# A change to a kernel

A Trainium2 kernel in raw Bass. Each change is traced through the code before it is run; then its result is given, and at the end why.

## The inputs

From the reference program:

~~~python
D_MODEL = 1024
BATCH = 1
SEQ = 512
DEPTH = 1
CONV_WIDTH = D_MODEL // 2
CONV_KERNEL = 31
N_HEADS = 8
HEAD_DIM = 64
ATT_WIDTH = N_HEADS * HEAD_DIM
N_BRANCH = 2
D_FF = -(-8 * D_MODEL // (3 * 256)) * 256
IN_COLS = 2 * CONV_WIDTH + 3 * ATT_WIDTH + N_BRANCH * D_MODEL
Q_BLOCK = 128
EPS = 1e-6
RET_HEADS = 8
RET_HEAD_DIM = 64
RET_WIDTH = RET_HEADS * RET_HEAD_DIM
RET_CHUNK = 128
MLA_HEADS = 8
MLA_NOPE_DIM = 64
MLA_ROPE_DIM = 32
MLA_V_DIM = 64
MLA_Q_RANK = 256
MLA_KV_RANK = 128
MLA_WIDTH = MLA_HEADS * MLA_V_DIM
MIX_WIDTH = RET_WIDTH + MLA_WIDTH
IN_WIDTH = 4 * RET_WIDTH + MLA_Q_RANK + MLA_KV_RANK + MLA_ROPE_DIM
D_FF_2 = 2816
CONV_WIDTH_2 = 3
ROPE_BASE = 10000.0
_drawn_inputs = setup_inputs
def setup_inputs(seed=0):
    out = dict(first_inputs(seed))
    for name, value in second_inputs(seed + 1).items():
        if name != "x":
            out[name + "_2"] = value
    return out
def setup_inputs(seed=0):
    import zlib
    import numpy as np
    out = dict(_drawn_inputs(seed))
    spreads = {}
    factors = {'pre_mix_g': 3.869,
     'post_mix_g': 3.693,
     'pre_ffn_g': 3.872,
     'post_ffn_g': 5.016,
     'conv_b': 4.258,
     'conv_ln_g': 6.907,
     'conv_ln_b': 7.653,
     'attn_norm_w_2': 3.933,
     'ret_gn_w_2': 8.0,
     'mla_q_norm_w_2': 8.0,
     'mla_kv_norm_w_2': 8.0,
     'ffn_norm_w_2': 13.995,
     'conv_b_2': 27.351,
     'final_norm_w_2': 8.355}
    for name, (base, spread) in spreads.items():
        noise = np.random.default_rng([zlib.crc32(name.encode()), seed]).standard_normal(out[name].shape)
        drawn = base * np.exp(spread * noise) if base else spread * noise
        out[name] = __import__('jax').numpy.asarray(drawn.astype(out[name].dtype))
    for name, factor in factors.items():
        out[name] = (out[name] * factor).astype(out[name].dtype)
    return out
~~~

## The kernel

This version passes the check below. Parts that the changes do not touch are left out, as marked.

~~~python
from contextlib import ExitStack
import numpy as np
import concourse.bass as bass
from concourse import mybir
F32 = mybir.dt.float32
F32R = mybir.dt.float32r
I32 = mybir.dt.int32
ACT = mybir.ActivationFunctionType
ALU = mybir.AluOpType
AX = mybir.AxisListType
P = 128
S = 512
D = 1024
DC = D // P
# ... lines 15 to 22 left out
NEG = -1e30
TAPS = 32
PAD = TAPS - 1
# ... lines 26 to 35 left out
ADA_FIRST = 16
# ... lines 37 to 50 left out
ZW = 1280
# ... lines 52 to 67 left out
        self.name, self.n, self.kc, self.g0, self.next = name, groups, chunks, first, None
# ... lines 69 to 79 left out
def build(nc, dram, out):
    st = plan()
# ... lines 82 to 93 left out
    mod, gain, c_act = fixed("mod", [P, 6 * DC]), fixed("gain", [P, 4, DC]), fixed("c_act", [P, DC])
    spare = fixed("spare", [P, 2])
    row_stat = fixed("row_stat", [P, 2, 16])
    rounded = fixed("rounded", [P, 5, P], F32R)
    ident, ones, block_mean = fixed("ident", [P, P]), fixed("ones", [P, P]), fixed("block_mean", [P, P])
    ident_r, tri_r, ones_neg_r, mask_kq_r, mask_qk_r = (rounded[:, k, :] for k in range(5))
    BASE = off[0]
    ROOM = 229344 - BASE
    def at(name, kb, shape, dt=F32):
        size = int(np.prod(shape[1:])) * 4
# ... lines 104 to 110 stand in the diff
    zbuf = at("zbuf", 24, [P, ZW])
    ada_acc = [at(f"ada_acc_{s}", 29 + s / 2, [P, P]) for s in range(2)]
    conv_tmp = at("conv_tmp", 30, [P, S])
    gates = at("gates", 32, [P, 2 * DC, S])
    u = at("u", 64, [P, 4, PAD + S])
# ... lines 116 to 145 left out
    kpe = at("kpe", 102.5, [P, S])
    rp = [at("rp0", 69, [P, ZW]), at("rp1", 32, [P, ZW])]
    r_hi = [t_hi, at("r_hi1", 96.5, [P, ZW], F32R)]
    r_lo = [t_lo, at("r_lo1", 52, [P, ZW], F32R)]
    mk, mv_rows, mq = at("mk", 16, [P, HEADS, S]), at("mv_rows", 32, [P, QB, S]), at("mq", 0, [P, HEADS, S])
    m_hi, m_lo = at("m_hi", 40, [P, 5, S], F32R), at("m_lo", 50, [P, 5, S], F32R)
# ... lines 152 to 158 stand in the diff
        sig_done tap
        qk_hi qk_lo v_hi v_lo z_done zm_done e_done l_done sp_done sph_done spl_done cum_done a_done ah_done al_done o_done o_evac
        gate_sig osp_hi osp_lo mean_ps mean_done xc_done
        merge_m mid_silu mid_f mid_hi_done mid_lo_done
# ... lines 163 to 166 left out
        mq_done qrope_done mqk_hi mqk_lo mv_hi mv_lo kst_hi kst_lo mz_done mx_done nmx_done mp_done rcp_done pn_done mt_done mth mtl
        mo_done mo_evac mos_hi mos_lo fin_done out_done""".split()
    with ExitStack() as ctx:
        sem = {n: ctx.enter_context(nc.semaphore(n)) for n in names}
# ... lines 171 to 175 left out
        mod_ps = z[:, ZW:ZW + 6 * DC]
# ... lines 177 to 179 left out
        def col(name, k=0, n=1):
            return vec[:, bass.ds(VEC[name] + k, n)]
# ... lines 182 to 186 left out
            return t[rows, bass.ds(k, 1), :].rearrange("p a n -> p (a n)")
        def pair_v(t):
            return t.rearrange("p (b n) -> p b n", b=QB)
        @block.sync
# ... lines 191 to 207 stand in the diff
                    sp.wait_ge(sem["w_lo_done"], g - 1)
                sp.dma_start(raw[slot][:, 0:stage.kc, :].rearrange("p k n -> p (k n)"),
                             dram["w_" + stage.name][bass.ds(k, 1)].rearrange("g p n -> p (g n)")).then_inc(raw_full[slot], 16)
            def load_ada(a, slot):
                if positive(a - 1):
                    sp.wait_ge(sem["ada_sum"], a - 1)
                if isinstance(a, int) and a == 0:
                    sp.wait_ge(sem["rounded"], 1)
                sp.dma_start(ada_raw[slot][:, :, :].rearrange("p k n -> p (k n)"),
                             dram["ada"][bass.ds(ADA_FIRST + a, 1)].rearrange("g p k n -> p (g k n)")).then_inc(ada_full[slot], 16)
            def stage_loads(stage, ada=None, per=0):
                def body(i):
                    for s in range(2):
# ... lines 221 to 232 stand in the diff
            stage_loads(st["att_out"])
            stage_loads(st["conv_out"])
            stage_loads(st["mix_out"])
            stage_loads(st["ffn_in0"])
            sp.wait_ge(sem["made_lo"], MADE["attn2"])
            sp.dma_start(pos_i[:, :], dram["positions"].to_broadcast([P, S])).then_inc(sem["in_pos"], 16)
            for name in ["ffn_out0", "ffn_in1", "ffn_out1", "ffn_in2", "ffn_out2"]:
                stage_loads(st[name])
            sp.wait_ge(sem["mid_lo_done"], 8 + FC)
            sp.dma_start(lag[:, :], dram["lag"]).then_inc(sem["in_lag"], 16)
            for name in ["latent", "ret_qk", "ret_val", "ret_gate", "up_v", "up_q", "up_k", "mix_out2",
                         "up0", "down0", "up1", "down1", "up2", "down2"]:
                stage_loads(st[name])
            for k in range(DC):
                sp.wait_ge(sem["fin_done"], k + 1)
                sp.dma_start(out[:, k], y[:, k]).then_inc(sem["out_done"], 16)
            sp.wait_ge(sem["out_done"], 16 * DC)
        @block.tensor
        def _(pe):
            mm = nc.tensor.matmul
# ... lines 253 to 255 left out
            def stat_sum(name):
# ... lines 257 to 259 left out
                mm(o_ps, ones[:, :], sq_sum[:, :], start=True, stop=True).then_inc(sem["stat_done"], 1)
            def stat_chunks(name):
                e, q0, n = NORMS[name]
                o_ps_read(name)
                for c in range(n):
                    pe.wait_ge(sem["sq_done"], q0 + c + 1)
                    mm(o_ps, ones[:, :], sq[(q0 + c) % 2][:, :], start=(c == 0), stop=(c == n - 1)).then_inc(sem["sum_done"], 1)
            PASSES = 3
            def tile(stage, slot, t, x_hi, x_lo, k0=0, rows=False, ready=None, passes=range(PASSES)):
                ps, kc = bank[2 * slot + t], stage.kc
                for r in range(2 if rows else 1):
                    for n in passes:
                        w, xv = ((w_hi, x_hi), (w_lo, x_hi), (w_hi, x_lo))[n]
                        for k in range(kc):
                            if ready and n == 0 and slot == 0 and t == 0 and r == 0 and k >= ready[2]:
                                pe.wait_ge(sem[ready[0]], ready[1] + k - ready[2] + 1)
                            first, final = n == 0 and k == 0, n == PASSES - 1 and k == kc - 1
# ... lines 277 to 321 left out
            def scores(zz, q_rows, k_rows, q_at, k_at, hi, lo, start_mask):
                for kb in range(QB):
                    a, w = BLOCK_AT[kb], BLOCK_W[kb]
                    for n, (kk, qq) in enumerate(((hi, hi), (hi, lo), (lo, hi))):
                        last = mm(zz[:, a:a + w], kk[k_rows, k_at, kb * P:(kb + 1) * P], qq[q_rows, q_at, kb * P:S],
                                  start=(n == 0 and kb < 3), stop=(n == 2), skip_group_check=True)
                    if start_mask:
                        last = mm(zz[:, a:a + P], ident_r, mask_kq_r, start=False, stop=True, skip_group_check=True)
                return last
            def values(o, vs_hi, vs_lo, v_at, p_hi, p_lo):
                for kb in range(QB):
                    a, w = BLOCK_AT[kb], BLOCK_W[kb]
                    for n, (vv, aa) in enumerate(((vs_hi, p_hi), (vs_hi, p_lo), (vs_lo, p_hi))):
                        last = mm(o[:, kb * P:S], vv[:, v_at, kb * P:(kb + 1) * P], aa[:, a:a + w],
# ... lines 336 to 348 stand in the diff
            def head(i, s):
                rows, n = slice(HD * s, HD * s + HD), 2 * i + s
                for r in range(2):
                    mod_column(16 + n * 2 + r, r)
# ... lines 353 to 355 left out
                weights(st["gate"].g0 + n)
# ... lines 357 to 359 left out
                for kb in range(QB):
                    a, w = BLOCK_AT[kb], BLOCK_W[kb]
                    for part in (t_hi, t_lo):
                        last = mm(z[:, a:a + w], tri_r, part[:, a:a + w], start=False, stop=True, skip_group_check=True)
# ... lines 364 to 411 left out
            pe.wait_ge(sem["group_free"], st["up_v"].g0)
# ... lines 413 to 423 left out
            for k in range(PAIRS):
# ... lines 425 to 427 left out
                mm(o_ps, block_mean[:, :], rqk[:, c, :], start=True, stop=True).then_inc(sem["gn_mean"], 1)
                weights(st["up_q"].g0 + k)
# ... lines 430 to 432 left out
                tile(st["up_q"], k % 2, 0, lat_hi, lat_lo)
                pe.wait_ge(sem["gn_sq"], k + 1)
                mm(o_ps, block_mean[:, :], sq[k % 2][:, :], start=True, stop=True).then_inc(sem["gn_var"], 1)
# ... lines 436 to 442 stand in the diff
                    pe.wait_ge(sem["mtl"], 2 * i + s - 1)
                for t in range(QB):
                    a, w = ROW_AT[t], ROW_W[t]
                    for n, (qq, kk) in enumerate(((m_hi, m_hi), (m_hi, m_lo), (m_lo, m_hi))):
                        mm(z2[s][:, a:a + w], qq[0:96, s, t * P:(t + 1) * P], kk[0:96, 2 + s, 0:w],
                           start=(n == 0), stop=(n == 2), skip_group_check=True)
                    last = mm(z2[s][:, a + w - P:a + w], ident_r, mask_qk_r, start=False, stop=True, skip_group_check=True)
                last.then_inc(sem["mz_done"], 1)
            def mla_transpose(i, s):
                pe.wait_ge(sem["pn_done"], 2 * i + s + 1)
                for kb in range(QB):
                    for t in range(kb, QB):
                        a = BLOCK_AT[kb] + (t - kb) * P
                        last = nc.tensor.transpose(z2[s][:, a:a + P], mp[s][:, ROW_AT[t] + kb * P:ROW_AT[t] + (kb + 1) * P],
                                                   ident[:, :])
                last.then_inc(sem["mt_done"], 1)
            def mla_values(i, s):
# ... lines 460 to 462 left out
                values(o2[s], m_hi, m_lo, 4, r_hi[s], mt_lo[s]).then_inc(sem["mo_done"], 1)
            def mla_period(i):
                mla_scores(i, 0)
                mla_transpose(i - 1, 1)
                mla_values(i - 1, 0)
# ... lines 468 to 475 stand in the diff
            mla_transpose(PAIRS - 1, 1)
            mla_values(PAIRS - 1, 0)
            mla_values(PAIRS - 1, 1)
# ... lines 479 to 487 left out
        def _(act):
# ... lines 489 to 493 left out
            def split_hi(stage, k, slot, half):
                g = stage.g0 + k
                act.wait_ge(raw_full[slot], 16 * (stage.g0 // 2 + half + 1))
                if positive(g - 1):
                    act.wait_ge(sem["tile_done"], 2 * g - 2)
                A(w_hi[slot][:, 0:stage.kc, :], raw[slot][:, 0:stage.kc, :], ACT.Copy).then_inc(sem["w_hi_done"], 1)
# ... lines 500 to 518 left out
            def arrived(stage, k, t):
                act.wait_ge(sem["tile_done"], 2 * (stage.g0 + k) + t + 1)
            def free(stage, k, ins_of):
                if positive(stage.g0 + k):
                    act.wait_ge(sem["group_free"], stage.g0 + k)
# ... lines 524 to 531 left out
            def rstd(width, wait, load=True):
# ... lines 533 to 539 left out
            def norm_rstd(name, width, load=True):
# ... lines 541 to 545 left out
                rstd(width, wait, load)
            def made(m, dst, shift=None, func=None):
                src = t_n[m % 2]
                act.wait_ge(sem["tn_done"], m + 1)
                if func is not None:
                    if m >= 2:
                        act.wait_ge(sem["made_lo"], m - 1)
                    A(h_f[m % 2][:, :], src[:, :], func, bias=shift).then_inc(sem["hf_done"], 1)
                    hf[0] += 1
                    act.wait_ge(sem["hf_done"], hf[0])
                    src, shift = h_f[m % 2], None
                if shift is None:
                    A(dst, src[:, :], ACT.Copy).then_inc(sem["made_hi"], 1)
                else:
                    A(dst, src[:, :], ACT.Identity, bias=shift).then_inc(sem["made_hi"], 1)
            act.wait_ge(sem["in_vec"], 16)
            A(c_act[:, :], col("c", 0, DC), ACT.Silu).then_inc(sem["c_act"], 1)
            act.wait_ge(sem["in_x"], 16)
            squares("pre_mix", lambda c: x[:, c, :], lambda c: None)
            act.wait_ge(sem["in_mats"], 64)
            A(rounded[:, :, :], const_raw[:, :, :], ACT.Copy).then_inc(sem["rounded"], 1)
# ... lines 567 to 574 stand in the diff
                arrived(st["glu"], k, 1)
                if positive(k - 1):
                    act.wait_ge(sem["group_free"], k - 1)
                A(glu_sig[s][:, :], bank[2 * s + 1], ACT.Sigmoid).then_inc(sem["sig_done"], 1)
            def qk(i, s, k, ahead):
                ahead()
                arrived(st["qk"], k, 0)
                A(qkT[:, 2 * k, :], bank[2 * s], ACT.Copy)
                arrived(st["qk"], k, 1)
                free(st["qk"], k, lambda: A(qkT[:, 2 * k + 1, :], bank[2 * s + 1], ACT.Copy))
            def rows_of(stage, dst):
                def evac(i, s, k, ahead):
# ... lines 587 to 589 left out
                    A(dst[:, 0:2, cols], bank[2 * s].rearrange("p (b n) -> p b n", b=2), ACT.Copy)
# ... lines 591 to 596 left out
            def stage_qk(i, q, k):
                A(stage_hi[:, 0, :], chunk(q, i), ACT.Copy, scale=HD ** -0.5).then_inc(sem["qk_hi"], 1)
                A(stage_hi[:, 1, :], chunk(k, PAIRS + i), ACT.Copy).then_inc(sem["qk_hi"], 1)
            def stage_v(i, v):
                A(pair_v(stage_hi[:, 2, :]), v[:, :, bass.ds(P * i, P)], ACT.Copy).then_inc(sem["v_hi"], 1)
            def head(i, s, n, ahead):
# ... lines 603 to 611 left out
                for j, (a, b) in enumerate(HALVES):
                    act.wait_ge(sem["sp_done"], 2 * n + j + 1)
                    A(t_hi[:, a:b], zbuf[:, a:b], ACT.Copy).then_inc(sem["sph_done"], 1)
# ... lines 615 to 621 left out
                for j, (a, b) in enumerate(HALVES):
                    act.wait_ge(sem["a_done"], 2 * n + j + 1)
                    A(t_hi[:, a:b], zbuf[:, a:b], ACT.Copy).then_inc(sem["ah_done"], 1)
# ... lines 625 to 628 left out
                A(chunk(qkT, i, rows), o_ps[rows, :], ACT.Copy).then_inc(sem["o_evac"], 1)
            nc.scalar.preload_act_table_set("natural_log_exp_and_others")
            act.wait_ge(sem["group_free"], st["gate"].g0)
# ... lines 632 to 634 left out
            for c in range(4):
                A(h_hi[:, 4 + c, :], qkT[:, c, :], ACT.Copy).then_inc(sem["osp_hi"], 1)
            act.wait_ge(sem["mean_ps"], 1)
            A(mean[:, :], o_ps, ACT.Copy, scale=1.0 / (4 * P)).then_inc(sem["mean_done"], 1)
            def att_out(i, s, k, ahead):
                if k < 3:
                    ahead()
                if k == 0:
                    act.wait_ge(sem["group_free"], st["att_out"].g0)
# ... lines 644 to 655 left out
            def merged(i, s, k, ahead):
                ahead()
                for t in range(2):
                    n = 2 * k + t
                    act.wait_ge(sem["mid_f"], n + 1)
                    A(mid_hi[:, n, :], gates[:, n, :], ACT.Copy).then_inc(sem["mid_hi_done"], 1)
# ... lines 662 to 675 left out
            def squares_after(stage, norm, of):
                def evac(i, s, k, ahead):
                    ahead()
                    act.wait_ge(sem["group_free"], stage.g0 + k + 1)
# ... lines 680 to 691 left out
            def gated(stage):
                def evac(i, s, k, ahead):
                    ahead()
                    arrived(stage, k, 0)
                    act.wait_ge(sem["group_free"], stage.g0 + k - 1)
                    A(act_a[s][:, :], bank[2 * s], ACT.Silu).then_inc(sem["mid_silu"], 1)
                    act.wait_ge(sem["group_free"], stage.g0 + k + 1)
# ... lines 699 to 714 left out
            def latent(i, s, k, ahead):
                ahead()
                arrived(st["latent"], k, 0)
                A(lat[:, 2 * k, :], bank[2 * s], ACT.Copy).then_inc(sem["lat_done"], 1)
# ... lines 719 to 738 left out
            act.wait_ge(sem["group_free"], st["latent"].g0 + 1)
# ... lines 740 to 751 left out
            act.wait_ge(sem["group_free"], st["up_v"].g0)
# ... lines 753 to 756 left out
            def ret_high(i, s):
                act.wait_ge(sem["rp_f"], 2 * i + s + 1)
                A(r_hi[s][:, :], rp[s][:, :], ACT.Copy).then_inc(sem["rp_hi"], 1)
            def ret_pair(i, final=False):
# ... lines 761 to 770 left out
                for s in range(2):
                    rows = slice(HD * s, HD * s + HD)
                    A(chunk(rqk, i, rows), o2[s][rows, :], ACT.Copy).then_inc(sem["ro_evac"], 1)
# ... lines 774 to 792 left out
            def queries(i, s, k, ahead):
# ... lines 794 to 799 left out
                rstd(1.0, lambda: act.wait_ge(sem["gn_var"], k + 1), load=(k == 0))
                act.wait_ge(sem["gn_y"], k + 1)
                A(h_hi[:, c, :], h_f[m % 2][:, :], ACT.Copy).then_inc(sem["made_hi"], 1)
                for t in range(2):
                    arrived(st["up_q"], k, t)
                    A(mq[0:HD, 2 * c + t, :], bank[2 * s + t][0:HD, :], ACT.Copy).then_inc(sem["mq_done"], 1)
            run(st["up_q"], queries)
# ... lines 807 to 814 stand in the diff
                A(m_hi[0:HD, 2 + s, :], chunk(mk, 2 * i + s, slice(0, HD)), ACT.Copy).then_inc(sem["mqk_hi"], 1)
            def mla_v(i):
                A(pair_v(m_hi[:, 4, :]), mv_rows[:, :, bass.ds(P * i, P)], ACT.Copy).then_inc(sem["mv_hi"], 1)
            def mla_exp(i, s):
# ... lines 819 to 824 left out
            def mla_high(i, s):
                act.wait_ge(sem["mt_done"], 2 * i + s + 1)
                A(r_hi[s][:, :], z2[s][:, 0:ZW], ACT.Copy).then_inc(sem["mth"], 1)
            def mla_out(i, s):
# ... lines 829 to 831 left out
                A(chunk(mq, 2 * i, rows), o2[s][rows, :], ACT.Copy).then_inc(sem["mo_evac"], 1)
            def mla_period(i, first=False, final=False):
                if not first:
                    mla_high(i - 1, 1)
                mla_exp(i, 0)
                if not final:
                    mla_qk(i + 1, 0)
                if not first:
                    mla_out(i - 1, 0)
                mla_high(i, 0)
                mla_exp(i, 1)
                if not final:
                    mla_qk(i + 1, 1)
# ... lines 845 to 852 stand in the diff
            mla_period(PAIRS - 1, final=True)
            mla_high(PAIRS - 1, 1)
            mla_out(PAIRS - 1, 0)
            mla_out(PAIRS - 1, 1)
            act.wait_ge(sem["mo_evac"], HEADS)
            for c in range(4):
                A(h_hi[:, 4 + c, :], mq[:, 2 * c, :], ACT.Copy).then_inc(sem["mos_hi"], 1)
            run(st["mix_out2"], squares_after(st["mix_out2"], "ffn2", lambda c: x[:, c, :]))
            norm_rstd("ffn2", D)
            for c in range(DC):
                made(MADE["ffn2"] + c, h_hi[:, c, :])
            def conv_gated(stage, part):
                def evac(i, s, k, ahead):
                    c0 = PART_AT[part] + k
# ... lines 867 to 869 left out
                    for t, buf in ((0, act_a[s]), (1, act_b[s])):
                        arrived(stage, k, t)
                        A(buf[:, :], bank[2 * s + t], ACT.Identity, scale=col("conv_w_2", 2 * 2 * FC + t * FC + chan),
                          bias=col("conv_b_2", t * FC + chan)).then_inc(sem["ident_done"], 1)
# ... lines 874 to 885 left out
        def _(dve):
            tt, ts, stt = nc.vector.tensor_tensor, nc.vector.tensor_scalar, nc.vector.scalar_tensor_tensor
            taps = [0]
            def less(out_lo, full, high):
                return tt(out_lo, full, high.bitcast(F32), ALU.subtract)
            def split_lo(stage, k, slot):
                dve.wait_ge(sem["w_hi_done"], stage.g0 + k + 1)
                less(w_lo[slot][:, 0:stage.kc, :], raw[slot][:, 0:stage.kc, :], w_hi[slot][:, 0:stage.kc, :]
                     ).then_inc(sem["w_lo_done"], 1)
            def run(stage, evac):
# ... lines 896 to 907 left out
                elif n > 2:
                    with dve.Fori(0, n - 1) as i:
# ... lines 910 to 913 left out
            def arrived(stage, k, t):
                dve.wait_ge(sem["tile_done"], 2 * (stage.g0 + k) + t + 1)
            def free(stage, k, ins_of):
                if positive(stage.g0 + k):
                    dve.wait_ge(sem["group_free"], stage.g0 + k)
                ins_of().then_inc(sem["group_free"], 1)
            def freed(stage, k):
# ... lines 921 to 929 stand in the diff
                    if c:
                        m = m0 + c - 1
                        dve.wait_ge(sem["made_hi"], m + 1)
                        full = (h_f if silu else t_n)[m % 2]
                        if shift:
                            last = stt(dst_lo[:, c - 1, :], full[:, :], shift(c - 1), dst_hi[:, c - 1, :].bitcast(F32), ALU.add, ALU.subtract)
                        else:
                            last = less(dst_lo[:, c - 1, :], full[:, :], dst_hi[:, c - 1, :])
# ... lines 938 to 964 stand in the diff
                arrived(st["glu"], k, 0)
                free(st["glu"], k, lambda: tt(u[:, k, PAD:PAD + S], glu_sig[s][:, :], bank[2 * s], ALU.mult))
            sums = [conv_tmp, conv3]
            def conv_start(pair):
                for a in range(2):
# ... lines 970 to 972 left out
                    ts(sums[a][:, :], u[:, c, 0:S], col("conv_w", c * TAPS), col("conv_b", c), ALU.mult, ALU.add).then_inc(sem["tap"], 1)
                taps[0] += 2
            def conv_tap(pair, j, before, last=False):
                for a in range(2):
                    c = 2 * pair + a
                    dve.wait_ge(sem["tap"], before - 1 + a)
                    stt(u[:, c, PAD:PAD + S] if last else sums[a][:, :], u[:, c, bass.ds(j, S)], col("conv_w", c * TAPS + j),
                        sums[a][:, :], ALU.mult, ALU.add).then_inc(sem["tap"], 1)
            def conv_beside(first):
                def evac(i, s, k, ahead):
                    ahead()
                    step = first + k
                    if step == 0:
                        conv_start(0)
                    for j in range(1 + 6 * step, min(1 + 6 * step + 6, TAPS)):
                        conv_tap(0, j, taps[0], j == TAPS - 1)
# ... lines 989 to 995 stand in the diff
            def stage_qk(i, before, q, k):
                dve.wait_ge(sem["qk_hi"], 2 * before + 2 * i + 1)
                stt(stage_lo[:, 0, :], chunk(q, i), HD ** -0.5, stage_hi[:, 0, :].bitcast(F32), ALU.mult, ALU.subtract
                    ).then_inc(sem["qk_lo"], 1)
                dve.wait_ge(sem["qk_hi"], 2 * before + 2 * i + 2)
                less(stage_lo[:, 1, :], chunk(k, PAIRS + i), stage_hi[:, 1, :]).then_inc(sem["qk_lo"], 1)
            def stage_v(i, before, v):
                dve.wait_ge(sem["v_hi"], before + i + 1)
                less(pair_v(stage_lo[:, 2, :]), v[:, :, bass.ds(P * i, P)], pair_v(stage_hi[:, 2, :])).then_inc(sem["v_lo"], 1)
            def head(i, s, n, ahead):
# ... lines 1006 to 1011 left out
                for a, b in HALVES:
                    ts(zbuf[:, a:b], z[:, a:b], 40.0, None, ALU.min).then_inc(sem["zm_done"], 1)
                some_taps(0)
                for j, (a, b) in enumerate(HALVES):
                    dve.wait_ge(sem["l_done"], 2 * n + j + 1)
                    tt(zbuf[:, a:b], z[:, a:b], zbuf[:, a:b], ALU.max).then_inc(sem["sp_done"], 1)
                for j, (a, b) in enumerate(HALVES):
                    dve.wait_ge(sem["sph_done"], 2 * n + j + 1)
                    less(t_lo[:, a:b], zbuf[:, a:b], t_hi[:, a:b]).then_inc(sem["spl_done"], 1)
# ... lines 1021 to 1023 left out
                for j, (a, b) in enumerate(HALVES):
                    dve.wait_ge(sem["ah_done"], 2 * n + j + 1)
                    less(t_lo[:, a:b], zbuf[:, a:b], t_hi[:, a:b]).then_inc(sem["al_done"], 1)
# ... lines 1027 to 1030 left out
            for c in range(PAIRS):
                dve.wait_ge(sem["osp_hi"], c + 1)
                less(h_lo[:, 4 + c, :], qkT[:, c, :], h_hi[:, 4 + c, :]).then_inc(sem["osp_lo"], 1)
# ... lines 1034 to 1036 left out
            for c in range(4):
                tt(convolved(c), convolved(c), mean[:, :], ALU.subtract).then_inc(sem["xc_done"], 1)
# ... lines 1039 to 1053 left out
            tt(mod[:, 2 * DC:], mod_ps[:, 2 * DC:], col("ada_b", 2 * DC, 4 * DC), ALU.add).then_inc(sem["mod_done"], 1)
            dve.wait_ge(sem["mod_done"], 1)
            tt(gain[:, 1, :], mod[:, 2 * DC:3 * DC], col("post_mix_g", 0, DC), ALU.mult).then_inc(sem["gain_done"], 1)
            stt(gain[:, 2, :], mod[:, 4 * DC:5 * DC], 1.0, col("pre_ffn_g", 0, DC), ALU.add, ALU.mult).then_inc(sem["gain_done"], 1)
            tt(gain[:, 3, :], mod[:, 5 * DC:6 * DC], col("post_ffn_g", 0, DC), ALU.mult).then_inc(sem["gain_done"], 1)
            def merged(i, s, k, ahead):
                ahead()
                dve.wait_ge(sem["gate_sig"], 2)
                for t in range(2):
# ... lines 1063 to 1071 left out
                    tt(gates[:, n, :], gates[:, n, :], gates[:, DC + n, :], ALU.add).then_inc(sem["mid_f"], 1)
                for t in range(2):
                    n = 2 * k + t
                    dve.wait_ge(sem["mid_hi_done"], n + 1)
                    less(mid_lo[:, n, :], gates[:, n, :], mid_hi[:, n, :]).then_inc(sem["mid_lo_done"], 1)
            def add_normed(first, g):
                for c in range(DC + 1):
                    if c < DC:
                        if c >= 2:
                            dve.wait_ge(sem["x_odd" if c % 2 else "x_even"], first // 2 + c // 2)
                        stt(t_n[c % 2][:, :], y[:, c, :], gain[:, g, c:c + 1], rs[:, :], ALU.mult, ALU.mult).then_inc(sem["upd_step"], 1)
                    if c % 2:
                        dve.wait_ge(sem["upd_step"], first + c)
                        tt(x[:, c - 1, :], x[:, c - 1, :], t_n[0][:, :], ALU.add).then_inc(sem["x_even"], 1)
                dve.wait_ge(sem["x_even"], first // 2 + DC // 2)
# ... lines 1087 to 1093 stand in the diff
            made(MADE["pre_ffn"], DC, lambda c: x[:, c, :], lambda c: gain[:, 2, c:c + 1], h_hi, h_lo,
                 lambda c: mod[:, 3 * DC + c:3 * DC + c + 1])
            def mid_low(m, k, s):
                dve.wait_ge(sem["mid_hi_done"], m + 1)
                less(chunk(mid_lo, k), act_p[s][:, :], chunk(mid_hi, k)).then_inc(sem["mid_lo_done"], 1)
            def gated(stage, part):
                def evac(i, s, k, ahead):
                    ahead()
                    dve.wait_ge(sem["mid_silu"], PART_AT[part] + k + 1)
                    arrived(stage, k, 1)
                    free(stage, k, lambda: tt(act_p[s][:, :], act_a[s][:, :], bank[2 * s + 1], ALU.mult))
                    mid_low(DC + PART_AT[part] + k, k, s)
# ... lines 1106 to 1121 left out
            def latent(i, s, k, ahead):
                ahead()
                if k:
                    arrived(st["latent"], 1, 1)
                    dve.wait_ge(sem["trig"], 4)
                    tt(rope_t[0][64:96, :], bank[2 * s + 1][64:96, :], cos_mla[64:96, :], ALU.mult).then_inc(sem["rope_m"], 1)
# ... lines 1128 to 1131 left out
                    tt(kpe[64:96, :], rope_t[0][64:96, :], rope_t[1][64:96, :], ALU.add).then_inc(sem["kpe_done"], 1)
            def rotary(i, s, k, ahead):
                ahead()
                for t in range(2):
# ... lines 1136 to 1146 left out
                    tt(swapped[t][:, :], swapped[t][:, :], sin_ret[:, :], ALU.mult).then_inc(sem["rope_s"], 1)
# ... lines 1148 to 1152 left out
                    tt(rqk[:, n, :], rope_t[t][:, :], swapped[t][:, :], ALU.add).then_inc(sem["rp_done"], 1)
# ... lines 1154 to 1172 left out
            def ret_low(i, s):
                dve.wait_ge(sem["rp_hi"], 2 * i + s + 1)
                less(r_lo[s][:, :], rp[s][:, :], r_hi[s][:, :]).then_inc(sem["rp_lo"], 1)
# ... lines 1176 to 1189 left out
            def rotate(k):
                c, s = PAIRS - 1 - k, k % 2
                for t in range(2):
# ... lines 1193 to 1196 left out
                    tt(rope_t[0][64:96, :], bank[2 * s + t][64:96, :], cos_mla[64:96, :], ALU.mult).then_inc(sem["rope_m"], 1)
# ... lines 1198 to 1205 left out
                    tt(mq[64:96, 2 * c + t, :], rope_t[0][64:96, :], rope_t[1][64:96, :], ALU.add).then_inc(sem["qrope_done"], 1)
            def queries(i, s, k, ahead):
                m, c = MADE["gn"] + k, PAIRS - 1 - k
                dve.wait_ge(sem["gn_mean"], k + 1)
                tt(rqk[:, c, :], rqk[:, c, :], o_ps, ALU.subtract).then_inc(sem["gn_xc"], 1)
# ... lines 1211 to 1215 left out
                normalised(m, rqk[:, c, :], col("ret_gn_w_2", c))
                dve.wait_ge(sem["tn_done"], m + 1)
                tt(h_f[m % 2][:, :], t_n[m % 2][:, :], rgate[:, c, :], ALU.mult).then_inc(sem["gn_y"], 1)
                dve.wait_ge(sem["made_hi"], m + 1)
                less(h_lo[:, c, :], h_f[m % 2][:, :], h_hi[:, c, :]).then_inc(sem["made_lo"], 1)
                if k == PAIRS - 1:
# ... lines 1222 to 1230 stand in the diff
                less(m_lo[0:96, s, :], chunk(mq, 2 * i + s, slice(0, 96)), m_hi[0:96, s, :]).then_inc(sem["mqk_lo"], 1)
                dve.wait_ge(sem["mqk_hi"], 4 * i + 2 * s + 2)
                less(m_lo[0:HD, 2 + s, :], chunk(mk, 2 * i + s, slice(0, HD)), m_hi[0:HD, 2 + s, :]).then_inc(sem["mqk_lo"], 1)
            def mla_v(i):
                dve.wait_ge(sem["mv_hi"], i + 1)
                less(pair_v(m_lo[:, 4, :]), mv_rows[:, :, bass.ds(P * i, P)], pair_v(m_hi[:, 4, :])).then_inc(sem["mv_lo"], 1)
            def mla_max(i, s):
# ... lines 1238 to 1244 left out
                ts(row_stat[:, s, 4:8], row_stat[:, s, 0:4], -MLA_SCALE, None, ALU.mult).then_inc(sem["nmx_done"], 1)
            def mla_norm(i, s):
# ... lines 1247 to 1250 left out
                for t in range(QB):
                    a, w = ROW_AT[t], ROW_W[t]
                    last = ts(mp[s][:, a:a + w], mp[s][:, a:a + w], row_stat[:, s, 12 + t:13 + t], None, ALU.mult)
                last.then_inc(sem["pn_done"], 1)
            def mla_low(i, s):
                dve.wait_ge(sem["mth"], 2 * i + s + 1)
                less(mt_lo[s][:, :], z2[s][:, 0:ZW], r_hi[s][:, :]).then_inc(sem["mtl"], 1)
            def mla_period(i, first=False, final=False):
                mla_max(i, 0)
                if not first:
                    mla_low(i - 1, 1)
                mla_norm(i, 0)
                if not final:
                    mla_qk(i + 1, 0)
                mla_max(i, 1)
                mla_low(i, 0)
                mla_norm(i, 1)
# ... lines 1268 to 1275 stand in the diff
            mla_period(PAIRS - 1, final=True)
            mla_low(PAIRS - 1, 1)
            for c in range(PAIRS):
                dve.wait_ge(sem["mos_hi"], c + 1)
                less(h_lo[:, 4 + c, :], mq[:, 2 * c, :], h_hi[:, 4 + c, :]).then_inc(sem["mos_lo"], 1)
# ... lines 1281 to 1283 left out
            made(MADE["ffn2"], DC, lambda c: x[:, c, :], lambda c: col("ffn_norm_w_2", c), h_hi, h_lo)
            def conv_gated(stage, part):
                def evac(i, s, k, ahead):
                    c0 = PART_AT[part] + k
                    ahead()
                    for t, buf in ((0, act_a[s]), (1, act_b[s])):
                        tap = lambda back: stt(buf[:, back:], bank[2 * s + t][:, 0:S - back],
                                               col("conv_w_2", ((2 - back) * 2 + t) * FC + c0), buf[:, back:], ALU.mult, ALU.add)
# ... lines 1292 to 1300 left out
                    tt(act_p[s][:, :], act_a[s][:, :], act_b[s][:, :], ALU.mult).then_inc(sem["mid_f"], 1)
# ... lines 1302 to 1308 left out
            for k in range(DC):
                stt(y[:, k, :], x[:, k, :], col("final_norm_w_2", k), rs[:, :], ALU.mult, ALU.mult).then_inc(sem["fin_done"], 1)
        @block.gpsimd
        def _(pool):
            tt, ts = nc.gpsimd.tensor_tensor, nc.gpsimd.tensor_scalar
            def sums(name):
                e, q0, n = NORMS[name]
                for q in range(q0, q0 + n):
# ... lines 1317 to 1321 left out
                    else:
                        pool.wait_ge(sem["sum_done"], q)
                        last = tt(sq_sum[:, :], sq_sum[:, :], sq[q % 2][:, :], ALU.add)
                    last.then_inc(sem["sum_done"], 1)
            def ada_tile(a, slot, half):
                r = ada_raw[slot]
                pool.wait_ge(ada_full[slot], 16 * (half + 1))
                tt(r[:, :, :], r[:, :, :], c_act[:, :].unsqueeze(2).to_broadcast([P, 8, P]), ALU.mult).then_inc(sem["ada_step"], 1)
                for k, n in enumerate((4, 2, 1)):
                    pool.wait_ge(sem["ada_step"], 3 * a + k + 1)
                    if n > 1:
                        tt(r[:, 0:n], r[:, 0:n], r[:, n:2 * n], ALU.add).then_inc(sem["ada_step"], 1)
                if positive(a - 1):
# ... lines 1335 to 1341 stand in the diff
                ada_tile(2 * i, 0, i)
                ada_tile(2 * i + 1, 1, i)
            for name in ["conv_ln", "post_mix"]:
                sums(name)
            def add_odd(first):
                for c in range(1, DC, 2):
                    pool.wait_ge(sem["upd_step"], first + c + 1)
                    tt(x[:, c, :], x[:, c, :], t_n[1][:, :], ALU.add).then_inc(sem["x_odd"], 1)
# ... lines 1350 to 1357 left out
            for kind, sin_t, cos_t in (("ret", sin_ret, cos_ret), ("mla", sin_mla, cos_mla)):
# ... lines 1359 to 1365 left out
                ts(sin_t[:, :], angle[:, :], scol("sign_" + kind), None, ALU.mult).then_inc(sem["ang_arg"], 1)
# ... lines 1367 to 1369 left out
                ts(cos_t[:, :], turns[:, :], -1.0, float(np.float32(np.pi / 2)), ALU.mult, ALU.add).then_inc(sem["ang_arg"], 1)
# ... lines 1371 to 1376 left out
def shape_constants():
    p, f = np.arange(P)[:, None], np.arange(P)[None, :]
    mats = {"ident": p == f, "tri": -1.0 * (p >= f), "ones_neg": -np.ones((P, P)), "mask_kq": NEG * (p >= f),
# ... lines 1380 to 1413 left out
def kernel(**inputs):
# ... lines 1415 to 1417 left out
    mats, small, lag = shape_constants()
# ... lines 1419 to 1427 left out
    dram = {name: nc.dram_tensor(name, v.shape, mybir.dt.from_np(v.dtype), kind="ExternalInput").ap() for name, v in arrays.items()}
# ... lines 1429 to 1433 left out
~~~

## The check

Each version is built for the chip and then run in the instruction-level simulator with its race detector on. The run must end, and the outputs must be finite and agree with the reference within bounds. A version can fail by a data race, a semaphore race, a deadlock, NaN or inf, wrong values, a read of memory that it has not written, or a refusal by the build. The simulator fills memory that was never written with NaN and refuses most reads of bytes that still belong to an earlier tile.

## Change 1, to the kernel above

~~~diff
--- before.py
+++ after.py
@@ -104,7 +104,6 @@
         assert kb * 1024 + size <= ROOM, (name, kb, size, ROOM)
         return nc.alloc_sbuf_tensor_at(name, shape, dt, offset=BASE + int(kb * 1024))
     ada_first = at("ada_first", 0, [P, ADA_FIRST, 8, P])
-    ada_acc0 = at("ada_acc0", 64, [P, 8, 2, P])
     const_raw = at("const_raw", 96.5, [P, 5, P])
     qkT = at("qkT", 0, [P, 2 * PAIRS, S])
     v_rows = at("v_rows", 16, [P, QB, S])
@@ -152,7 +151,7 @@
     mp = [at("mp0", 74.5, [P, ZW]), at("mp1", 79.5, [P, ZW])]
     mt_lo = [t_lo, at("mt_lo1", 60, [P, ZW], F32R)]
     names = """in_const in_mats in_vec in_x in_lag in_pos ada_f0 ada_f1 ada_f2 ada_f3 ada_f4 ada_f5 ada_f6 ada_f7 ada_a0 ada_a1 raw_full0 raw_full1
-        rounded c_act ada0_step ada0_sum mod0_cols mod0_done gain_step gain_done
+        rounded c_act mod0_cols mod0_done gain_first gain_done pads
         w_hi_done w_lo_done tile_done group_free
         sq_done sum_done stat_done ms_done rs_done tn_done hf_done made_hi made_lo upd_step x_even x_odd
         ada_step ada_sum mod_cols mod_done
@@ -191,17 +190,6 @@
         def _(sp):
             sp.dma_start(small[:, :], dram["small"]).then_inc(sem["in_const"], 16)
             sp.dma_start(vec[:, :], dram["vec"]).then_inc(sem["in_vec"], 16)
-            def load_first(pieces):
-                for b in pieces:
-                    sp.dma_start(ada_first[:, 2 * b:2 * b + 2], dram["ada"][2 * b:2 * b + 2].rearrange("g p k n -> p g k n")
-                                 ).then_inc(sem[f"ada_f{b}"], 16)
-            load_first(range(2))
-            sp.dma_start(x[:, :, :], dram["x"]).then_inc(sem["in_x"], 16)
-            load_first(range(2, 5))
-            sp.dma_start(const_raw[:, :, :], dram["mats"][:, 0:5, :]).then_inc(sem["in_mats"], 16)
-            for t, k in ((ident, 0), (ones, 5), (block_mean, 6)):
-                sp.dma_start(t[:, :], dram["mats"][:, k, :]).then_inc(sem["in_mats"], 16)
-            load_first(range(5, 8))
             def load(stage, k, slot):
                 g = stage.g0 + k
                 if positive(g - 1):
@@ -221,12 +209,26 @@
                         load(stage, 2 * i + s, s)
                         for r in range(per):
                             load_ada(ada + (2 * i + s) * per + r, r if per > 1 else s)
-                first = 1 if stage.g0 == 0 or ada == 0 else 0
-                if first:
-                    body(0)
-                with sp.Fori(first, stage.n // 2) as i:
+                with sp.Fori(0, stage.n // 2) as i:
                     body(i)
-            stage_loads(st["glu"], 0, 1)
+            def load_first(pieces):
+                for c in pieces:
+                    for half in range(2):
+                        sp.dma_start(ada_first[:, 2 * c + half], dram["ada"][half * DC + c]).then_inc(sem[f"ada_f{c}"], 16)
+            sp.dma_start(x[:, :, :], dram["x"]).then_inc(sem["in_x"], 16)
+            load_first(range(2))
+            sp.dma_start(const_raw[:, :, :], dram["mats"][:, 0:5, :]).then_inc(sem["in_mats"], 16)
+            for t, k in ((ident, 0), (ones, 5), (block_mean, 6)):
+                sp.dma_start(t[:, :], dram["mats"][:, k, :]).then_inc(sem["in_mats"], 16)
+            load_first(range(2, 5))
+            load(st["glu"], 0, 0)
+            load_first(range(5, DC))
+            load(st["glu"], 1, 1)
+            for s in range(2):
+                load_ada(s, s)
+            for k in range(2, 4):
+                load(st["glu"], k, k % 2)
+                load_ada(k, k % 2)
             stage_loads(st["qk"], 4, 2)
             stage_loads(st["val"], 12, 2)
             stage_loads(st["gate"], 16, 2)
@@ -336,13 +338,22 @@
                                   start=(n == 0 and kb == 0), stop=(n == 2 and kb == QB - 1), skip_group_check=True)
                 return last
             pe.wait_ge(sem["in_mats"], 64)
+            pe.wait_ge(sem["c_act"], 1)
+            def first_columns(c):
+                pe.wait_ge(sem[f"ada_f{c}"], 32)
+                if c:
+                    pe.wait_ge(sem["mod0_done"], c)
+                for half in range(2):
+                    at_col = half * DC + c
+                    for k in range(DC):
+                        last = mm(mod_ps[:, at_col:at_col + 1], ada_first[:, 2 * c + half, k, :], c_act[:, k:k + 1],
+                                  start=(k == 0), stop=(k == DC - 1))
+                last.then_inc(sem["mod0_cols"], 1)
+            first_columns(0)
             stat_sum("pre_mix")
-            for b in range(8):
-                pe.wait_ge(sem["ada0_sum"], b + 1)
-                for k in range(2):
-                    last = mm(mod_ps[:, 2 * b + k:2 * b + k + 1], ada_acc0[:, b, k, :], ones[:, 0:1], start=True, stop=True)
-                last.then_inc(sem["mod0_cols"], 1)
-            pe.wait_ge(sem["mod0_done"], 1)
+            for c in range(1, DC):
+                first_columns(c)
+            pe.wait_ge(sem["mod0_done"], DC)
             gemm(st["glu"], h_hi, h_lo, ready=("made_lo", MADE["pre_mix"], 0), ada=0, per=1)
             gemm(st["qk"], h_hi, h_lo, ada=4, per=2)
             gemm(st["val"], h_hi, h_lo, rows=True, ada=12, per=2)
@@ -436,7 +447,6 @@
                 tile(st["up_q"], k % 2, 1, lat_hi, lat_lo)
             gemm(st["up_k"], lat_hi, lat_lo, k0=2)
             pe.wait_ge(sem["group_free"], st["mix_out2"].g0)
-            pe.wait_ge(sem["kst_lo"], 2)
             def mla_scores(i, s):
                 pe.wait_ge(sem["mqk_lo"], 4 * i + 2 * s + 2)
                 if positive(2 * i + s - 1):
@@ -468,8 +478,9 @@
                 mla_scores(i, 1)
                 mla_transpose(i, 0)
                 mla_values(i - 1, 1)
-            mla_scores(0, 0)
-            mla_scores(0, 1)
+            for s in range(2):
+                pe.wait_ge(sem["kst_lo"], s + 1)
+                mla_scores(0, s)
             mla_transpose(0, 0)
             with pe.Fori(1, PAIRS) as i:
                 mla_period(i)
@@ -567,8 +578,8 @@
             act.wait_ge(sem["in_const"], 16)
             norm_rstd("pre_mix", D)
             split_hi(st["glu"], 0, 0, 0)
-            act.wait_ge(sem["mod0_done"], 1)
             for c in range(DC):
+                act.wait_ge(sem["mod0_done"], c + 1)
                 made(MADE["pre_mix"] + c, h_hi[:, c, :], mod[:, c:c + 1])
             def glu(i, s, k, ahead):
                 ahead()
@@ -807,8 +818,6 @@
             run(st["up_k"], keys)
             act.wait_ge(sem["kpe_done"], 1)
             act.wait_ge(sem["group_free"], st["mix_out2"].g0)
-            for s in range(2):
-                A(m_hi[64:96, 2 + s, :], kpe[64:96, :], ACT.Copy).then_inc(sem["kst_hi"], 1)
             act.wait_ge(sem["qrope_done"], HEADS)
             def mla_qk(i, s):
                 A(m_hi[0:96, s, :], chunk(mq, 2 * i + s, slice(0, 96)), ACT.Copy).then_inc(sem["mqk_hi"], 1)
@@ -845,8 +854,9 @@
                 if not first:
                     mla_out(i - 1, 1)
                 mla_v(i)
-            mla_qk(0, 0)
-            mla_qk(0, 1)
+            for s in range(2):
+                A(m_hi[64:96, 2 + s, :], kpe[64:96, :], ACT.Copy).then_inc(sem["kst_hi"], 1)
+                mla_qk(0, s)
             mla_period(0, first=True)
             with act.Fori(1, PAIRS - 1) as i:
                 mla_period(i)
@@ -921,9 +931,11 @@
                 dve.wait_ge(sem["group_free"], stage.g0 + k + 1)
             def normalised(m, src, g):
                 stt(t_n[m % 2][:, :], src, g, rs[:, :], ALU.mult, ALU.mult).then_inc(sem["tn_done"], 1)
-            def made(m0, n, src, g, dst_hi, dst_lo, shift=None, silu=False, between=None):
+            def made(m0, n, src, g, dst_hi, dst_lo, shift=None, silu=False, before=None, between=None):
                 for c in range(n + 1):
                     if c < n:
+                        if before:
+                            before(c)
                         if c >= 2:
                             dve.wait_ge(sem["made_lo"], m0 + c - 1)
                         normalised(m0 + c, src(c), g(c))
@@ -938,27 +950,18 @@
                         last.then_inc(sem["made_lo"], 1)
                     if c == 2 and between:
                         between()
-            dve.wait_ge(sem["c_act"], 1)
-            for b in range(8):
-                dve.wait_ge(sem[f"ada_f{b}"], 16)
-                for k in range(8):
-                    for t in range(2):
-                        part, acc = ada_first[:, 2 * b + t, k, :], ada_acc0[:, b, t, :]
-                        if k == 0:
-                            last = ts(acc, part, c_act[:, 0:1], None, ALU.mult)
-                        else:
-                            dve.wait_ge(sem["ada0_step"], 15 * b + 2 * k - 1 + t)
-                            last = stt(acc, part, c_act[:, k:k + 1], acc, ALU.mult, ALU.add)
-                        last.then_inc(sem["ada0_step" if (k, t) != (7, 1) else "ada0_sum"], 1)
-            dve.wait_ge(sem["mod0_cols"], 8)
-            tt(mod[:, 0:ADA_FIRST], mod_ps[:, 0:ADA_FIRST], col("ada_b", 0, ADA_FIRST), ALU.add).then_inc(sem["mod0_done"], 1)
-            nc.vector.memset(u[:, :, 0:PAD], 0.0).then_inc(sem["gain_step"], 1)
-            dve.wait_ge(sem["mod0_done"], 1)
-            stt(gain[:, 0, :], mod[:, DC:2 * DC], 1.0, col("pre_mix_g", 0, DC), ALU.add, ALU.mult).then_inc(sem["gain_done"], 1)
-            dve.wait_ge(sem["gain_done"], 1)
+            nc.vector.memset(u[:, :, 0:PAD], 0.0).then_inc(sem["pads"], 1)
+            dve.wait_ge(sem["in_vec"], 16)
             dve.wait_ge(sem["rs_done"], 1)
+            def modulate(c):
+                both = lambda t: t.rearrange("p (h c) -> p c h", h=2)[:, c, :]
+                dve.wait_ge(sem["mod0_cols"], c + 1)
+                tt(both(mod[:, 0:2 * DC]), both(mod_ps[:, 0:2 * DC]), both(col("ada_b", 0, 2 * DC)), ALU.add).then_inc(sem["mod0_done"], 1)
+                dve.wait_ge(sem["mod0_done"], c + 1)
+                stt(gain[:, 0, c:c + 1], mod[:, DC + c:DC + c + 1], 1.0, col("pre_mix_g", c), ALU.add, ALU.mult).then_inc(sem["gain_first"], 1)
+                dve.wait_ge(sem["gain_first"], c + 1)
             made(MADE["pre_mix"], DC, lambda c: x[:, c, :], lambda c: gain[:, 0, c:c + 1], h_hi, h_lo, lambda c: mod[:, c:c + 1],
-                 between=lambda: split_lo(st["glu"], 0, 0))
+                 before=modulate, between=lambda: split_lo(st["glu"], 0, 0))
             def glu(i, s, k, ahead):
                 ahead()
                 dve.wait_ge(sem["sig_done"], k + 1)
@@ -989,7 +992,7 @@
                         taps[0] += 2
                 return evac
             run(st["glu"], glu)
-            dve.wait_ge(sem["gain_step"], 1)
+            dve.wait_ge(sem["pads"], 1)
             dve.wait_ge(sem["group_free"], st["qk"].g0)
             run(st["qk"], conv_beside(0))
             run(st["val"], conv_beside(4))
@@ -1087,7 +1090,7 @@
                 dve.wait_ge(sem["x_odd"], first // 2 + DC // 2)
             run(st["conv_out"], merged)
             run(st["mix_out"], lambda i, s, k, ahead: ahead())
-            dve.wait_ge(sem["gain_done"], 4)
+            dve.wait_ge(sem["gain_done"], 3)
             dve.wait_ge(sem["rs_done"], 3)
             add_normed(0, 1)
             dve.wait_ge(sem["rs_done"], 4)
@@ -1222,9 +1225,6 @@
                     rotate(k)
             run(st["up_q"], queries)
             run(st["up_k"], only_ahead)
-            for s in range(2):
-                dve.wait_ge(sem["kst_hi"], s + 1)
-                less(m_lo[64:96, 2 + s, :], kpe[64:96, :], m_hi[64:96, 2 + s, :]).then_inc(sem["kst_lo"], 1)
             dve.wait_ge(sem["qrope_done"], HEADS)
             def mla_qk(i, s):
                 dve.wait_ge(sem["mqk_hi"], 4 * i + 2 * s + 1)
@@ -1268,8 +1268,10 @@
                 if not final:
                     mla_qk(i + 1, 1)
                 mla_v(i)
-            mla_qk(0, 0)
-            mla_qk(0, 1)
+            for s in range(2):
+                dve.wait_ge(sem["kst_hi"], s + 1)
+                less(m_lo[64:96, 2 + s, :], kpe[64:96, :], m_hi[64:96, 2 + s, :]).then_inc(sem["kst_lo"], 1)
+                mla_qk(0, s)
             mla_period(0, first=True)
             with dve.Fori(1, PAIRS - 1) as i:
                 mla_period(i)
@@ -1335,7 +1337,7 @@
                     pool.wait_ge(sem["mod_cols"], a - 1)
                 tt(ada_acc[slot][:, :], r[:, 0, :], r[:, 1, :], ALU.add).then_inc(sem["ada_sum"], 1)
             sums("pre_mix")
-            pool.wait_ge(sem["ada0_sum"], 8)
+            pool.wait_ge(sem["mod0_cols"], DC)
             ada_tile(0, 0, 0)
             ada_tile(1, 1, 0)
             with pool.Fori(1, ADA_REST // 2) as i:
~~~

### Trace

1. Hunks in diff order.
 - `ada_acc0` (64 KiB offset, 8192 B) is removed.
 - `ada0_step`, `ada0_sum` and `gain_step` go; `gain_first` and `pads` come.
 - Sync: `load_first` now issues two DMAs per `ada_f{c}`, in a new interleaving with x, mats, glu weights and `load_ada`. `stage_loads` always loops from 0.
 - PE: `first_columns(c)` accumulates 8 fp32 matmuls per column into `mod_ps`.
 - PE/ACT/DVE: the kpe copies (`kst_hi`, `kst_lo`) interleave with `mla_qk(0, s)`.
 - ACT waits `mod0_done` per chunk.
 - DVE: `modulate(c)` runs inside `made`; the memset of `u` pads moves to the front; `gain_done` 4 becomes 3.
 - Pool waits `mod0_cols` DC.

2. Do the new loads put the right group in the right slot? `ada_first[:, 2 * c + half]` is [128, 8, 128] and receives `dram["ada"][half * DC + c]`, the same shape. c=0 fills slots 0 and 1 with groups 0 and 8; c=3 gives slots 6, 7 with groups 3, 11; c=7 gives 14, 15 with 7, 15. PE reads slot `2 * c + half` into column `half * DC + c`. The mapping agrees. Each semaphore gets 2×16, and PE waits 32, the whole total. Two DMAs share it, but only the full sum is waited for, so partial completions cannot satisfy it.

3. Arithmetic: the old form was sum over k of `ada[p,k,n]*c_act[p,k]`, then a matmul with ones over p. The new form contracts p per k and accumulates k=0..7 in PSUM. The sum is the same, fp32 throughout. `c_act[:, k:k+1]` is [128,1] fp32, the shape class of the former `ones[:, 0:1]`. `pe.wait_ge(sem["c_act"], 1)` covers the read.

4. PSUM bits: `mod_ps` starts at column 1280, in the third bank of z (1024..1535). A start at k==0 clears written-bits for the bank, per the Trainium skill's PSUM page, but not data. Each column's group ends at k==7 before the next begins, so no open group loses its sum; finished columns keep their data.

5. Can PE write this bank while DVE reads it? DVE reads columns c and 8+c after `mod0_cols` ≥ c+1, which rides on the last matmul of half 1. PE before c waits `mod0_done` ≥ c, posted by the DVE read c-1. c=1 waits 1, c=4 waits 4, c=7 waits 7; then `wait_ge(mod0_done, DC)` precedes glu. Reads and writes alternate, so there is no bank collision there. `stat_sum` sits between c=0 and c=1 and writes `o_ps`; DVE modulates only after `rs_done` 1, so that statistic has been read before PE passes `mod0_done` 1.

6. Does that ordering cycle? PE column 0 needs only `in_mats`, `c_act`, `ada_f0`. `stat_sum` needs squares, from ACT and Pool. ACT makes `rs_done`, then `split_hi`, then waits `mod0_done` 1. DVE passes `in_vec`, `rs_done`, modulates 0 and posts 1. PE goes on to c=1. In DVE trip c, `made_hi` for c-1 needs ACT with `mod0_done` c, already posted. At c==2 `split_lo` needs `w_hi_done` 1, given before ACT's `made` loop. Trip 8 does only the last low part. No cycle.

7. Sync queue: none of the 16 first pieces, x or mats has a wait before it. `load(glu,0)` and `load(glu,1)` have g-1 of -1 and 0. `load_ada(0,0)` waits `rounded`, which ACT posts after x and mats, both already issued. `load(glu,2,0)` waits 1 on `w_lo_done`, from DVE trip 2. `load_ada(2,0)` waits `ada_sum` 1: Pool needs `mod0_cols` 8, whose pieces were all issued. `load(glu,3,1)` waits 2, given in DVE's glu run, after `made`. Is glu four groups? qk's ada starts at 4 with one per glu group, so 0..3 is complete. Other stages loop n//2 trips from 0 as before.

8. `ada_first` covers 0 to 64 KiB. Who may now write there while PE or DMA still uses it? `ada_acc_0` at 29 KiB is written by Pool after `mod0_cols` 8, when all PE reads are complete. qkT, v_rows, gates and conv_tmp come after glu starts, behind `mod0_done` 8. ACT and DVE now write h_hi, h_lo, t_n and w_lo slot 0 while later pieces are in flight. Their offsets are left out. For h_hi/h_lo, the printed use bounds them: qkT (0..16), v_rows (16..24), zbuf (24..29), ada_acc, conv_tmp and gates (32..64) all hold data while those operands are still read by qk/val/gate products. So h_hi and h_lo cannot lie in that range. w_lo likewise serves gate products beside them. t_n's address is not printed; no fault can be taken from it.

9. The memset of `u` pads is now DVE's first instruction. Pads lie at 64 KiB + c·2172 B, last near +6640 B, inside the former `ada_acc0` range, which was active at this same time; glu writes start at column 31. `pads` 1 is waited before the taps. Nothing shown reuses those bytes in between.

10. Operands of `modulate`: "p (h c) -> p c h" with h=2, then `[:, c, :]`, gives [128,2] with step 8 for mod, mod_ps and ada_b. One input is PSUM, one SBUF, which the PSUM page allows for VectorE. The following `stt` reads mod column 8+c behind `mod0_done` c+1, and gain is read behind `gain_first` c+1, so the same-engine read-after-write has its semaphores. ACT's bias column c is ordered by `mod0_done` c+1; the next write touches c+1 and c+9 only.

11. Removed waits: DVE no longer waits `c_act`. Its vec reads are covered by `in_vec` 16. Pool's c_act read was ordered through `ada0_sum`; it now goes through `mod0_cols`, which PE posts after waiting `c_act`. x is ordered through `rs_done`, which follows ACT's `in_x`. `gain_done` now gets three increments (gain rows 1, 2, 3) and the wait is 3. Row 0 has `gain_first`.

12. MLA: ACT order becomes kst 0, qk(0,0), kst 1, qk(0,1). DVE follows `kst_hi` 1, low, `mqk_hi` 1, 2, then `kst_hi` 2, `mqk_hi` 3, 4. PE waits `kst_lo` 1 and `mqk_lo` 2, then `kst_lo` 2 and `mqk_lo` 4. Do scores for s=0 touch s=1 bytes? They read chunks 0 and 2; s=1 writes chunks 1 and 3. They are disjoint. kpe at 102.5 KiB is untouched by m_hi (40..50) and m_lo (50..60), and r_hi1 ends at 101.5.

13. Weighing: no printed line leads to a fault. The riskiest access is the DVE read of `mod_ps` between PE writes to the same bank, closed by `pe.wait_ge(sem["mod0_done"], c)`. The residual risk is the unprinted address of t_n. The forecast is a pass.

Verdict before the run: it passes the check (chance of passing: 88 in 100).

### Result

The version passed the check.

## Why change 1 passed

A near version deadlocked:

~~~text
DeadlockException: Deadlock detected!
simulate(): machine quiescent with 43 timeline(s) still parked — deadlock:
  core 0 I-10161: parked on SemWait { wait: SyncWait { sync_type: semaphore, id: 120, ant_name: Some("mod0_cols"), wait_mode: sem_ge_imm, wait_value: Some(8), wait_reg: None }, receive_overhead_ns: 8 }
  core 0 I-173: parked on SemWait { wait: SyncWait { sync_type: semaphore, id: 126, ant_name: Some("w_lo_done"), wait_mode: sem_ge_imm, wait_value: Some(1), wait_reg: None }, receive_overhead_ns: 0 }
[cut]
~~~

From that version to this one:

~~~diff
--- before.py
+++ after.py
@@ -350,8 +350,7 @@
                                   start=(k == 0), stop=(k == DC - 1))
                 last.then_inc(sem["mod0_cols"], 1)
-            for c in range(3):
-                first_columns(c)
+            first_columns(0)
             stat_sum("pre_mix")
-            for c in range(3, DC):
+            for c in range(1, DC):
                 first_columns(c)
             pe.wait_ge(sem["mod0_done"], DC)
~~~

The easiest break is a wait cycle between PE and DVE. `first_columns(c)` with c above 0 waits `mod0_done` at c. DVE posts the first `mod0_done` in `modulate(0)`, which stands after `dve.wait_ge(sem["rs_done"], 1)`. ACT produces that `rs_done` in `norm_rstd("pre_mix", D)`, from the sum that PE's `stat_sum("pre_mix")` writes. So PE may issue only `first_columns(0)` before `stat_sum`, since that call alone has no `mod0_done` wait. This version does so, and every later column finds its post already possible.

The near version ran `for c in range(3)` before `stat_sum`. PE stopped at c = 1 on `mod0_done` 1, DVE on `rs_done` 1, and the sum that would release both stood behind PE's own wait. `mod0_cols` stayed at 1. That fits the message: I-10161 waits for `mod0_cols` at 8, likely Pool before `ada_tile(0, 0, 0)`; I-173 waits for `w_lo_done` at 1, likely the sync queue's `load(st["glu"], 2, 0)`, as DVE never reached `split_lo`. Both are victims; the PE and DVE waits are not in the printed part. The rule comes from the code: each queue runs in order, and a wait must not stand before the instruction that its post depends on.

On a chip. No chip run of this version is shown, and a pass in the simulator leaves that open.

The trace in hindsight. The forecast was right. Step 6 decided it: it follows `stat_sum`, `rs_done`, `modulate` and `mod0_done` 1 with only column 0 ahead of the sum, which is exactly what the near version broke. Step 5 states the same dependence for the bank. Step 8 rests on left-out offsets of `h_hi`, `h_lo`, `w_lo` and `t_n`; the pass settles those doubts for the simulator. Step 7 rests on the unseen body of `positive` and of DVE's glu run, and step 6 on the left-out body of `rstd`; the run ended, so none of them hid a cycle.

To carry over. When a block on one engine gains a wait for another engine's progress and is moved near a reduction, follow that post back through every engine and check that it does not need an instruction queued behind the new wait.
